# A change to a kernel

A Trainium2 kernel in raw Bass. Each change is traced through the code before it is run; then its result is given, and at the end why.

## The inputs

From the reference program:

~~~python
D_MODEL = 1024
BATCH = 1
SEQ = 128
DEPTH = 2
DEC_BATCH = 1
DEC_SEQ = 128
PAST_LEN = 128
GRID_W = 64
N_EVEN = (DEPTH + 1) // 2
N_ODD = DEPTH // 2
POOL_WINDOWS = (2, 4, 8, 16)
POOL_GROUPS = 4
POOL_GROUP_DIM = D_MODEL // 8
POOL_DIM = POOL_GROUPS * POOL_GROUP_DIM
HEAD_DIM = 64
N_Q_HEADS = (D_MODEL // 2) // HEAD_DIM
N_KV_HEADS = 2
Q_PER_KV = N_Q_HEADS // N_KV_HEADS
Q_DIM = N_Q_HEADS * HEAD_DIM
KV_DIM = N_KV_HEADS * HEAD_DIM
ATTN_WINDOW = 128
ATTN_BLOCK = 128
ATTN_SCALE = HEAD_DIM ** -0.5
ROPE_BASE = 10000.0
ROPE_AXIS_DIM = HEAD_DIM // 2
IN_AB = POOL_DIM + Q_DIM + 2 * KV_DIM
MIX_AB = POOL_DIM + Q_DIM
CONV_DIM = D_MODEL
CONV_WIDTH = 31
N_GROUPS = 4
EXPERTS_PER_GROUP = 4
N_EXPERTS = N_GROUPS * EXPERTS_PER_GROUP
TOP_K_IN_GROUP = 2
EXPERT_HIDDEN = D_MODEL // 2
EPS = 1e-6
NEG_BIG = -1e30
kernel_name = "hybrid_pool_swa_conformer_hmoe_dit_step"
~~~

The reference program's inputs, by name, type and shape:

~~~text
x_prompt: float32 [1, 128, 1024]
x_sample: float32 [1, 128, 1024]
cache_k: float32 [1, 1, 128, 2, 64]
cache_v: float32 [1, 1, 128, 2, 64]
c: float32 [1, 1024]
c_ctx: float32 [1024]
w_ada: float32 [2, 1024, 6144]
b_ada: float32 [2, 6144]
norm_mix_g: float32 [2, 1024]
norm_ffn_g: float32 [2, 1024]
w_in_ab: float32 [1, 1024, 1280]
pool_w: float32 [1, 4, 128, 128]
pool_scale: float32 [1, 512]
attn_sink: float32 [1, 8]
w_out_ab: float32 [1, 1024, 1024]
conv_w1: float32 [1, 1024, 2048]
conv_b1: float32 [1, 2048]
conv_dw: float32 [1, 31, 1024]
conv_dw_b: float32 [1, 1024]
conv_ln_g: float32 [1, 1024]
conv_ln_b: float32 [1, 1024]
conv_w2: float32 [1, 1024, 1024]
conv_b2: float32 [1, 1024]
router_grp: float32 [2, 1024, 4]
router_exp: float32 [2, 4, 1024, 4]
moe_w1: float32 [2, 16, 1024, 512]
moe_w3: float32 [2, 16, 1024, 512]
moe_w2: float32 [2, 16, 512, 1024]
final_g: float32 [1024]
~~~

## The kernel

This version passes the check below. Parts that the changes do not touch are left out, as marked.

~~~python
from contextlib import ExitStack
import numpy as np
import concourse.bass as bass
from concourse import mybir
P = 128
ALU = mybir.AluOpType
ACT = mybir.ActivationFunctionType
F32 = mybir.dt.float32
AX = mybir.AxisListType
D = 1024
DC = D // P
TG = 128
NT = 2 * TG
# ... lines 14 to 17 left out
FC = FF // P
EPS = 1e-6
SCALE = HD ** -0.5
TAPS = 31
HALF = TAPS // 2
UL = TG + 2 * HALF
# ... lines 24 to 32 stand in the diff
LIMIT = CAP + 0.5
TW = 512
C_ID, C_ROT, C_COS, C_SIN, C_CNT, C_SEL, C_IOTA, C_UPPER = 0, 128, 256, 384, 512, 1024, 1026, 1090
C_W = 1218
# ... lines 37 to 51 stand in the diff
             w_in_ab, pool_w, pool_scale, attn_sink, w_out_ab, conv_w1, conv_b1, conv_dw, conv_dw_b,
             conv_ln_g, conv_ln_b, conv_w2, conv_b2, router_grp, router_exp, moe_w1, moe_w3, moe_w2,
             final_g, shape_consts, y_prompt, y_sample, state_k, state_v):
    with ExitStack() as ctx:
# ... lines 56 to 59 left out
        ps = ctx.enter_context(nc.psum_tensor("ps", [P, 8, 512], F32))
        psx = ps[:, 0:4, :].rearrange("p b (h t) -> p (b h) t", h=2)
        ps_part = ps[:, 7, :]
        ps_ada = ps[:, 6, 384:480].rearrange("p (m g) -> p m g", g=2)
        ps_norm = ps[:, 5, 0:NT]
        ps_rank = ps[:, 5, NT + 64:NT + 112].rearrange("p (s e) -> p s e", s=3)
        ps_logit = ps[:, 5, NT:NT + 64].rearrange("p (g j) -> p g j", g=2)
        ring = sb("ring", [P, SLOTS, DC * TW])
        cst = sb("cst", [P, C_W])
        ones = sb("ones", [P, P])
        zrow = sb("zrow", [1, 512])
        xtok = sb("xtok", [P, 2, D])
        diag = xtok[:, :, :].rearrange("p g d -> p (g d)").rearrange("p (n q) -> p n q", q=P)
        xT = sb("xT", [P, DC, NT])
        hT = sb("hT", [P, DC, NT])
        sq = sb("sq", [P, DC, NT])
        vec = sb("vec", [P, V_ROWS])
        bias = sb("bias", [P, 2, 48])
        dw = sb("dw", [P, DC, TAPS])
# ... lines 79 to 81 left out
        csil = sb("csil", [P, DC, 32])
        part = sb("part", [P, 2, TW])
# ... lines 84 to 116 left out
        upad = work[:, 0:DC * 2 * UL].rearrange("p (c g t) -> p c g t", c=DC, g=2)
        conv = work[:, 2560:2560 + DC * NT].rearrange("p (c t) -> p c t", c=DC)
# ... lines 119 to 133 left out
        rg = sb("rg", [P, 12, 2, 4])
        rs = sb("rs", [P, 12, 2])
# ... lines 136 to 144 left out
        sel = cst[:, C_SEL:C_SEL + 2]
# ... lines 146 to 149 left out
        tiles_used = sem("tiles_used")
# ... lines 151 to 163 left out
        part_ready = sem("part_ready")
        mod_done = sem("mod_done")
        diag_ready = sem("diag_ready")
        diag_used = sem("diag_used")
        dconv_done = sem("dconv_done")
        dconv_ready = sem("dconv_ready")
        mod_taken = sem("mod_taken")
# ... lines 171 to 177 left out
        s_dve = sem("s_dve")
# ... lines 179 to 196 left out
        glu_done = sem("glu_done")
        sig_ready = sem("sig_ready")
        u_ready = sem("u_ready")
        tap_done = sem("tap_done")
# ... lines 201 to 211 left out
        gexp_in = sem("gexp_in")
        gexp_out = sem("gexp_out")
# ... lines 214 to 244 left out
        def wtile(key):
            w = ring[:, TILE[key] % SLOTS, :]
            return w.rearrange("p (k n) -> p k n", k=FC if key[0] == "w2" else DC)
        def landed(eng, key):
            n = TILE[key]
            eng.wait_ge(slot_full[n % SLOTS], 16 * (n // SLOTS + 1))
        def used(eng, key):
            eng.wait_ge(tiles_used, TILE[key] + 1)
# ... lines 253 to 257 left out
        SOURCE = {
# ... lines 259 to 261 left out
            "cw1": lambda l, n: conv_w1[0, :, n * TW:(n + 1) * TW],
            "cw2": lambda l, n: conv_w2[0, :, n * TW:(n + 1) * TW],
# ... lines 264 to 267 left out
        def _(sp):
            def load(key):
                n = TILE[key]
                src = SOURCE[key[0]](key[1], key[2])
                width = src.shape[1]
                dst = ring[:, n % SLOTS, 0:DC * width].rearrange("p (k n) -> p k n", k=DC)
                if n >= SLOTS:
                    sp.wait_ge(tiles_used, n - SLOTS + 1)
                sp.dma_start(dst, src.rearrange("(k p) n -> p k n", p=P)).then_inc(slot_full[n % SLOTS], 16)
            for g, x in enumerate((x_prompt, x_sample)):
                sp.dma_start(xtok[:, g, :], x[0]).then_inc(s_x, 16)
            sp.wait_ge(small_issued, 2)
            for key in STREAM[:TILE["w1", 0, 0]]:
                load(key)
            def load_experts(l):
                first = TILE["w1", l, 0]
                with sp.Fori(0, PAIRS) as i:
                    for j, w in enumerate((moe_w1, moe_w3, moe_w2)):
                        for u in range(2):
# ... lines 287 to 289 left out
                            src = w[l, bass.ds(i * 2 + u, 1)].rearrange("o (k p) n -> p (o k) n", p=P)
                            sp.wait_ge(tiles_used, i * 6 + (n - SLOTS + 1))
                            sp.dma_start(dst, src).then_inc(slot_full[n % SLOTS], 16)
            load_experts(0)
            for key in STREAM[TILE["w2", 0, NE - 1] + 1:TILE["w1", 1, 0]]:
                load(key)
            load_experts(1)
            for g, y in enumerate((y_prompt, y_sample)):
                sp.wait_ge(out_ready[g], 2)
                sp.dma_start(y[0], xtok[:, g, :]).then_inc(s_out, 16)
            sp.wait_ge(s_out, 64)
        @block.tensor
# ... lines 302 to 327 stand in the diff
                    last = mm(dst, ones[:, :], src[:, k, :], k == 0, k == DC - 1)
                last.then_inc(done, 1)
            def norm_sums(n):
                column_sums(ps_norm, sq, sq_ready[n], lambda k: k + 1, ss_done[n])
# ... lines 332 to 343 left out
            for k in range(DC):
                nc.tensor.transpose(ps[:, 5, k * TAPS:(k + 1) * TAPS], rows_dw[:, k * P:(k + 1) * P],
                                    ident[0:TAPS, 0:TAPS])
# ... lines 347 to 349 left out
            pe.wait_ge(s_fill, 2)
            mm(ps[:, 4, 256:256 + NH], ones[0:1, :],
               sinkrow[0:1, :].rearrange("o (i r) -> o r i", r=2)).then_inc(s_vt, 1)
# ... lines 353 to 359 stand in the diff
                for m in range(4):
                    for k in range(DC):
                        if ready is not None and m == 0:
                            pe.wait_ge(ready, k + 1)
                        last = mm(out(m), w[:, k, m * P:(m + 1) * P], hT[:, k, :], k == 0, k == DC - 1)
                last.then_inc(tiles_used, 1)
            project(("in", 0, 0), lambda m: psx[:, m, :], h_ready[0])
            project(("in", 0, 1), lambda m: psx[:, 4 + m, :])
            landed(pe, LAST_IN)
            w = ring[:, TILE[LAST_IN] % SLOTS, 0:DC * 2 * P].rearrange("p (k n) -> p k n", k=DC)
            for k in range(DC):
                mm(ps[:, 4, 0:NT], w[:, k, 0:P], hT[:, k, :], k == 0, k == DC - 1)
            for k in range(DC):
                mm(ps[:, 5, 0:2 * P], hT[:, k, 0:TG], w[:, k, 0:2 * P], k == 0, k == DC - 1)
            for k in range(DC):
                last = mm(ps[:, 4, NT:NT + P], hT[:, k, TG:NT], w[:, k, P:2 * P], k == 0, k == DC - 1)
# ... lines 376 to 382 stand in the diff
            pe.wait_ge(a_ready, 1)
            pe.wait_ge(kv_ready, 1)
            pe.wait_ge(qk_ready, 2)
            for r in range(2):
                lo, hi = 64 * r, 64 * r + 64
                for i in range(4):
                    kv = (2 * i + r) // 4
                    mm(ps[:, r, i * P:(i + 1) * P], qT[lo:hi, i, 0:TG], kT[lo:hi, int(kv != r), 0:TG])
            nc_last = None
            for r in range(2):
                lo, hi = 64 * r, 64 * r + 64
                for i in range(4):
                    kv = (2 * i + r) // 4
                    at = (i % 2) * 2 * P
                    b = 2 + 2 * r + i // 2
                    mm(ps[:, b, at:at + P], qT[lo:hi, i, TG:NT], kT[lo:hi, int(kv != r), TG:NT])
# ... lines 399 to 405 stand in the diff
                last = nc.tensor.transpose(ps[:, n // 4, (n % 4) * P:(n % 4 + 1) * P], probs[:, n, :], ident)
                if n % 4 == 3:
                    last.then_inc(pt_done, 1)
            pe.wait_ge(pt_ready, 6)
            for r in range(2):
                for i in range(4):
# ... lines 412 to 414 left out
                    mm(psx[64 * r:64 * r + 64, i, 0:TG], kvctx[:, P + 64 * kv:P + 64 * kv + 64], probsT[:, h, :])
                    mm(psx[64 * r:64 * r + 64, i, TG:NT], vlat[:, v], probsT[:, 8 + 2 * h, :], True, False)
                    last = mm(psx[64 * r:64 * r + 64, i, TG:NT], cvtok[:, v], probsT[:, 9 + 2 * h, :], False, True)
            last.then_inc(pv_done, 1)
            pe.wait_ge(pooled_ready, 1)
            for m in range(4):
                last = mm(psx[:, 4 + m, :], poolw[:, m, :], apad[:, m, :, APAD:APAD + TG])
            last.then_inc(pool_done, 1)
            pe.wait_ge(mix_ready, 2)
            for n in range(2):
                key = ("out", 0, n)
                landed(pe, key)
                w = wtile(key)
                for m in range(4):
                    for k in range(DC):
                        last = mm(psx[:, 4 * n + m, :], w[:, k, m * P:(m + 1) * P], mixT[:, k, :],
                                  k == 0, k == DC - 1)
                    if m == 1:
                        last.then_inc(y_done[0], 1)
                last.then_inc(tiles_used, 1)
            norm_sums(1)
# ... lines 436 to 443 stand in the diff
                for g in range(2):
                    for k in range(DC):
                        last = nc.tensor.transpose(ps[:, 2 * g + k // 4, (k % 4) * P:(k % 4 + 1) * P],
# ... lines 447 to 452 stand in the diff
                mm(ps_rank[:, 1, :], ones[:, :], mask[:, 0, :], False, True)
                mm(ps_rank[:, 2, :], ones[:, :], mask[:, 0, :], True, False)
                mm(ps_rank[:, 2, :], ones[:, :], mask[:, 1, :], False, True).then_inc(rank_done, 1)
                pe.wait_ge(htok_ready, 4 * l + 4)
                for b in range(4):
                    mm(ps[:, b, :], zrow[0:1, 0:P], zrow[0:1, :])
# ... lines 459 to 463 left out
                with pe.Fori(0, PAIRS) as i:
# ... lines 465 to 467 left out
                    dense = pe.value_load(overflow[0:1, bass.ds(i, 1)], min_val=0, max_val=1)
                    with pe.If(dense == 0):
# ... lines 470 to 473 left out
                        for k in range(DC):
                            for g in range(2):
                                last = mm(ps[:, 4 + k // 4, (k % 4) * P:(k % 4 + 1) * P],
# ... lines 477 to 479 left out
                        for w, bank, j in ((w1, 6, 0), (w3, 7, 2)):
# ... lines 481 to 486 left out
                            for k in range(DC):
                                if j == 0 and k == 4:
                                    pe.wait_ge(hsel_hi, n + 1)
                                for u in range(2):
                                    c = slice(CAP * u, CAP * u + CAP)
                                    last = mm(ps[c, bank, :], hsel[:, k, c], w[u][:, k, :], k == 0, k == DC - 1)
                            last.then_inc(tiles_used, 2)
# ... lines 494 to 502 left out
                        for h in range(2):
                            for f in range(FC):
                                if h == 0 and f % 2 == 0:
                                    pe.wait_ge((hidT_lo, hidT_hi)[f // 2], n + 1)
                                for u in range(2):
                                    c = slice(CAP * u, CAP * u + CAP)
                                    last = mm(ps[c, 4 + h, :], hidT[:, f, c], w2[u][:, f, h * 512:(h + 1) * 512],
# ... lines 510 to 512 left out
                        last.then_inc(tiles_used, 2)
                        pe.wait_ge(ysel_lo, n + 1)
                        for m in range(DC):
# ... lines 516 to 519 left out
                            last = mm(psx[:, m, :], ysel[:, m * P:(m + 1) * P], spread, False, True)
                        last.then_inc(pair_done, 1)
                    with pe.Else():
                        pe.wait_ge(gdiag_ready, n + 1)
                        mm(ps[:, 4, :], ones[:, :], gate_diag).then_inc(gatebc_done, 1)
                        pe.wait_ge(gatebc_ready, n + 1)
                        for u in range(2):
                            tile_landed(u)
                            tile_landed(2 + u)
                            for m in range(FC):
                                for w, at in ((w1[u], 0), (w3[u], NT)):
                                    for k in range(DC):
                                        last = mm(ps[:, 4 + m, at:at + NT], w[:, k, m * P:(m + 1) * P],
# ... lines 533 to 535 left out
                            for f in range(FC):
                                pe.wait_ge(dense_act_ready, n * 2 * FC + (FC * u + f + 1))
                                for m in range(DC):
                                    last = mm(psx[:, m, :], w2[u][:, f, m * P:(m + 1) * P], dense_act[:, f, :],
                                              False, True)
                                    if f == m == 0:
                                        last.then_inc(tiles_used, 1 + 2 * u)
                        last.then_inc(pair_done, 1)
                        pe.sem_inc(spread_done, 1)
                        pe.sem_inc(gather_done, 2)
                        pe.sem_inc(turn_done, 2)
                        pe.sem_inc(ysel_done, 1)
# ... lines 548 to 554 stand in the diff
                    key = ("cw1", 1, h + j)
                    landed(pe, key)
                    w = wtile(key)
                    for m in range(4):
                        b = (4 * h + m) % 6
                        if half == 0 and 4 * h + m >= 6:
                            pe.wait_ge(u_ready, 4 * h + m - 5)
                        for k in range(DC):
                            if h == 0 and half == 0 and m == 0:
                                pe.wait_ge(h_ready[2], k + 1)
                            last = mm(ps[:, b, half * NT:(half + 1) * NT], w[:, k, m * P:(m + 1) * P],
                                      hT[:, k, :], k == 0, k == DC - 1)
# ... lines 567 to 583 stand in the diff
            column_sums(ps[:, 4, 0:NT], sq, csq_ready, lambda k: k + 1, var_done)
            for n in range(2):
                key = ("cw2", 1, n)
                landed(pe, key)
                w = wtile(key)
                for m in range(4):
                    for k in range(DC):
                        if n == 0 and m == 0:
                            pe.wait_ge(cs_ready, k + 1)
                        last = mm(psx[:, 4 * n + m, :], w[:, k, m * P:(m + 1) * P], hT[:, k, :],
# ... lines 594 to 596 left out
                last.then_inc(tiles_used, 1)
            norm_sums(3)
            moe(1, 3)
# ... lines 600 to 607 left out
        def _(act):
# ... lines 609 to 628 left out
            nc.scalar.activation(csil[:, :, 0:2].rearrange("p k g -> p g k"), vec[:, V_CCTX:V_CCTX + 2 * DC].rearrange("p (g k) -> p g k", g=2),
                                 ACT.Silu).then_inc(s_csil, 1)
            def norm_act(n, shift, meanwhile=None):
                for k in range(DC):
                    act.wait_ge(x_ready[n], k + 1)
                    nc.scalar.activation(sq[:, k, :], xT[:, k, :], ACT.Square).then_inc(sq_ready[n], 1)
                act.wait_ge(ss_done[n], 1)
                nc.scalar.activation(root[:, :], ps_norm, ACT.Sqrt, bias=eps[:, 0:1],
                                     scale=1.0 / D).then_inc(root_ready[n], 1)
                if meanwhile is not None:
                    meanwhile()
                if shift is None:
                    return
                for k in range(DC):
                    act.wait_ge(hpre_ready[n], k + 1)
                    for g in range(2):
                        last = nc.scalar.activation(hT[:, k, g * TG:(g + 1) * TG], hT[:, k, g * TG:(g + 1) * TG],
                                                    ACT.Identity, bias=mod[:, shift[0], shift[1] + k, g:g + 1])
                    last.then_inc(h_ready[n], 1)
            def take_part(keys):
                for key in keys:
                    n = ADA[key]
                    used(act, key)
                    if n >= 2:
# ... lines 653 to 659 stand in the diff
                                 psx[:, 0:4, :].rearrange("p c (g t) -> p c g t", g=2), ACT.Copy).then_inc(a_ready, 1)
            act.wait_ge(qkv_done, 1)
            nc.scalar.activation(kvctx[:, :], ps[:, 5, 0:2 * P], ACT.Copy).then_inc(kv_ready, 1)
# ... lines 663 to 669 stand in the diff
                                     bias=nmax[:, 0, h:h + 1], scale=SCALE,
                                     accum_out=rsum[:, 0, h:h + 1]).then_inc(exp_ready, 1)
            for h in range(NH):
                nc.scalar.activation(probs[:, 8 + 2 * h:10 + 2 * h, :],
                                     ps[:, 2 + h // 2, (h % 2) * NT:(h % 2 + 1) * NT].rearrange(
                                         "p (s k) -> p s k", s=2), ACT.Exp,
                                     bias=nmax[:, 1, h:h + 1], scale=SCALE,
# ... lines 677 to 683 stand in the diff
            act.wait_ge(pv_done, 1)
# ... lines 685 to 697 stand in the diff
                    n = i + l * PAIRS
                    dense = act.value_load(overflow[0:1, bass.ds(i, 1)], min_val=0, max_val=1)
                    with act.If(dense == 0):
                        act.wait_ge(gather_done, n * 2 + 1)
                        nc.scalar.activation(hsel[:, 0:4, :], ps[:, 4, :].rearrange("p (k j) -> p k j", k=4),
                                             ACT.Copy).then_inc(hsel_lo, 1)
                        act.wait_ge(tiles_used, i * 6 + (first + 2))
                        nc.scalar.activation(sil, ps[:, 6, :], ACT.Silu).then_inc(sil_ready, 1)
                        act.wait_ge(turn_done, n * 2 + 1)
                        nc.scalar.activation(hidT[:, 0:2, :], ps[:, 6, 0:2 * P].rearrange("p (f j) -> p f j", f=2),
                                             ACT.Copy).then_inc(hidT_lo, 1)
                        act.wait_ge(ysel_done, n + 1)
                        nc.scalar.activation(ysel[:, 0:512], ps[:, 4, :], ACT.Copy).then_inc(ysel_lo, 1)
                        act.sem_inc(dense_sil_ready, 2 * FC)
                    with act.Else():
# ... lines 713 to 718 left out
                                                     ACT.Silu).then_inc(dense_sil_ready, 1)
                        act.sem_inc(hsel_lo, 1)
                        act.sem_inc(sil_ready, 1)
# ... lines 722 to 739 stand in the diff
                            act.wait_ge(dconv_done, before // (TAPS + 1) + 1)
                        else:
# ... lines 742 to 751 stand in the diff
                act.wait_ge(cent_ready, k + 1)
                nc.scalar.activation(sq[:, k, :], conv[:, k, :], ACT.Square).then_inc(csq_ready, 1)
            act.wait_ge(var_done, 1)
            nc.scalar.activation(root[:, :], ps[:, 4, 0:NT], ACT.Sqrt, bias=eps[:, 0:1],
                                 scale=1.0 / D).then_inc(croot_ready, 1)
            for k in range(DC):
                act.wait_ge(cn_ready, k + 1)
                nc.scalar.activation(hT[:, k, :], conv[:, k, :], ACT.Silu, bias=vec[:, V_LNB + k:V_LNB + k + 1],
                                     scale=vec[:, V_LNG + k:V_LNG + k + 1]).then_inc(cs_ready, 1)
            for k in range(DC):
                product(act, y_done[2], "cw2", 1, k)
                nc.scalar.activation(sq[:, k, :], psx[:, k, :], ACT.Identity,
                                     bias=vec[:, V_CB2 + k:V_CB2 + k + 1]).then_inc(yb_ready, 1)
            norm_act(3, (1, 24))
            moe_act(1)
            norm_act(4, None)
            for g in range(2):
                act.wait_ge(out_t, g + 1)
                nc.scalar.activation(xtok[:, g, 0:512], ps[:, 2 * g, :], ACT.Copy).then_inc(out_ready[g], 1)
        @block.gpsimd
        def _(pool):
# ... lines 773 to 775 left out
            vrow(V_CB1, conv_b1[0])
# ... lines 777 to 786 left out
            nc.gpsimd.memset(csil[:, :, :], 0.0).then_inc(s_fill, 1)
            nc.gpsimd.memset(ones[:, :], 1.0)
# ... lines 789 to 795 left out
            for n in range(4):
# ... lines 797 to 799 left out
                nc.gpsimd.tensor_tensor(dst[:, n:4, :, 0:length], src[:, n:4, :, 0:length],
                                        src[:, n:4, :, step:step + length], ALU.add).then_inc(s_pool, 1)
                pool.wait_ge(s_pool, 3 * n + 1)
                lo = APAD - WINDOWS[n] // 2
                nc.gpsimd.tensor_tensor(mean4[:, :, :], dst[:, n, :, lo:lo + TG],
                                        icnt[:, n:n + 1, :].to_broadcast([P, 2, TG]), ALU.mult).then_inc(s_pool, 1)
# ... lines 806 to 812 left out
        def _(dve):
# ... lines 814 to 819 left out
            def take_mod(l, p0, p1):
                dve.wait_ge(mod_done, ADA["ada", l, 2 * p1 - 1] + 1)
                a, b = 8 * p0, 8 * p1
                link(V.tensor_tensor(mod[:, l, a:b, :], ps_ada[:, a:b, :],
                                     bias[:, l, a:b].unsqueeze(2).to_broadcast([P, b - a, 2]), ALU.add))
                for which, p, v in ((0, 1, V_NMIX), (1, 4, V_NFFN)):
                    if p0 <= p < p1:
                        g = vec[:, v + DC * l:v + DC * (l + 1)].unsqueeze(2).to_broadcast([P, DC, 2])
                        link(V.scalar_tensor_tensor(out=gain[:, l, which], in0=mod[:, l, 8 * p:8 * p + 8, :],
                                                    scalar=1.0, in1=g, op0=ALU.add, op1=ALU.mult))
                dve.sem_inc(mod_taken, 1)
# ... lines 831 to 852 left out
            V.tensor_copy(vec[:, :], ps[:, 4, 0:V_ROWS]).then_inc(s_vec, 1)
# ... lines 854 to 864 left out
            take_mod(0, 0, 2)
# ... lines 866 to 876 left out
            V.tensor_tensor(rt[:, 0:4, :], qT[:, :, TG:NT], cos.unsqueeze(1).to_broadcast([P, 4, TG]), ALU.mult)
            link(V.tensor_tensor(rt[:, 4, :], kT[:, 0, TG:NT], cos, ALU.mult))
            dve.wait_ge(rot_done, 1)
            V.tensor_tensor(rt2[:, 0:4, :], ps[:, 2, :].rearrange("p (c t) -> p c t", c=4),
                            sin.unsqueeze(1).to_broadcast([P, 4, TG]), ALU.mult)
            link(V.tensor_tensor(rt2[:, 4, :], ps[:, 4, 0:P], sin, ALU.mult))
            V.tensor_tensor(qT[:, :, TG:NT], rt[:, 0:4, :], rt2[:, 0:4, :], ALU.add).then_inc(qk_ready, 1)
            link(V.tensor_tensor(kT[:, 0, TG:NT], rt[:, 4, :], rt2[:, 4, :], ALU.add))
            V.tensor_copy(kT[0:64, 1, TG:NT], kT[64:128, 0, TG:NT])
            V.tensor_copy(kT[64:128, 1, TG:NT], kT[0:64, 0, TG:NT]).then_inc(qk_ready, 1)
            take_mod(0, 2, 4)
# ... lines 888 to 890 left out
            link(V.scalar_tensor_tensor(out=nmax[:, :, :], in0=smax[:, :, :], scalar=SCALE,
                                        in1=sink[:, :].unsqueeze(1).to_broadcast([P, 2, NH]),
                                        op0=ALU.mult, op1=ALU.max))
            V.tensor_scalar(nmax[:, :, :], nmax[:, :, :], -1.0, None, ALU.mult).then_inc(nmax_ready, 1)
            dve.wait_ge(nmax_ready, 1)
            V.tensor_tensor(esink[:, :, :], nmax[:, :, :], sink[:, :].unsqueeze(1).to_broadcast([P, 2, NH]),
                            ALU.add).then_inc(nmax_ready, 1)
            dve.wait_ge(exp_ready, 17)
            link(V.tensor_tensor(rden[:, :, :], rsum[:, :, :], esink[:, :, :], ALU.add))
            link(V.reciprocal(rden[:, :, :], rden[:, :, :]))
            for h in range(NH):
                last = V.tensor_scalar(probs[:, h, :], probs[:, h, :], rden[:, 0, h:h + 1], None, ALU.mult)
            last.then_inc(probs_ready, 1)
            for h in range(NH):
                last = V.tensor_scalar(probs[:, 8 + 2 * h:10 + 2 * h, :], probs[:, 8 + 2 * h:10 + 2 * h, :],
# ... lines 906 to 912 stand in the diff
                    pt_ready, 1)
            dve.wait_ge(pool_done, 1)
            for m in range(4):
                last = V.tensor_scalar(mixT[:, m, :], psx[:, 4 + m, :], vec[:, V_PSC + m:V_PSC + m + 1], None,
                                       ALU.mult)
# ... lines 918 to 920 left out
            def first_match(out, eq, a, b):
                link(V.tensor_copy(a, eq))
                link(V.tensor_tensor(a[:, :, 1:4], eq[:, :, 1:4], eq[:, :, 0:3], ALU.add))
                link(V.tensor_copy(b, a))
                link(V.tensor_tensor(b[:, :, 2:4], a[:, :, 2:4], a[:, :, 0:2], ALU.add))
                link(V.scalar_tensor_tensor(out=out, in0=b, scalar=1.0, in1=eq, op0=ALU.is_equal, op1=ALU.mult))
            def wide(v, n=4):
                return v.unsqueeze(2).to_broadcast([P, 2, n])
            def route(l):
                dve.wait_ge(route_done, l + 1)
                link(V.tensor_copy(lg[:, :, :], ps_logit[:, :, 0:20]))
                gl = lg[:, :, 16:20]
                gmax, m1, m2, gsum, t0 = rs[:, 4], rs[:, 5], rs[:, 6], rs[:, 7], rs[:, 8]
                link(V.tensor_reduce(gmax, gl, AX.X, ALU.max))
                link(V.tensor_tensor(rg[:, 0], gl, wide(gmax), ALU.subtract))
                link(V.tensor_tensor(rg[:, 2], gl, wide(gmax), ALU.is_equal))
                first_match(rg[:, 3], rg[:, 2], rg[:, 4], rg[:, 5])
                sel = rg[:, 3].unsqueeze(3).to_broadcast([P, 2, 4, 4])
                r4 = r1[:, :, :].rearrange("p g (a e) -> p g a e", a=4)
                link(V.tensor_tensor(r4, lg[:, :, 0:16].rearrange("p g (a e) -> p g a e", a=4), sel, ALU.mult))
                link(V.tensor_reduce(rg[:, 6], r4.rearrange("p g a e -> p g e a"), AX.X, ALU.add))
                link(V.tensor_reduce(m1, rg[:, 6], AX.X, ALU.max))
                link(V.tensor_tensor(rg[:, 2], rg[:, 6], wide(m1), ALU.is_equal))
                first_match(rg[:, 7], rg[:, 2], rg[:, 4], rg[:, 5])
                link(V.scalar_tensor_tensor(out=rg[:, 8], in0=rg[:, 7], scalar=-1e30, in1=rg[:, 6],
                                            op0=ALU.mult, op1=ALU.add))
                link(V.tensor_reduce(m2, rg[:, 8], AX.X, ALU.max))
                link(V.tensor_tensor(rg[:, 2], rg[:, 8], wide(m2), ALU.is_equal))
                first_match(rg[:, 9], rg[:, 2], rg[:, 4], rg[:, 5])
                link(V.tensor_tensor(rg[:, 11], rg[:, 7], rg[:, 9], ALU.add))
                V.tensor_tensor(mask[:, :, :].rearrange("p g (a e) -> p g a e", a=4), sel,
                                rg[:, 11].unsqueeze(2).to_broadcast([P, 2, 4, 4]), ALU.mult).then_inc(mask_ready, 1)
                V.tensor_tensor(rs[:, 0], m1, m1, ALU.subtract)
                V.tensor_tensor(rs[:, 1], m2, m1, ALU.subtract).then_inc(gexp_in, 1)
                dve.wait_ge(gexp_out, 2 * l + 2)
                link(V.tensor_reduce(gsum, rg[:, 1], AX.X, ALU.add))
                link(V.tensor_tensor(t0, rs[:, 2], rs[:, 3], ALU.add))
                link(V.tensor_tensor(t0, t0, gsum, ALU.mult))
                link(V.reciprocal(t0, t0))
                link(V.tensor_tensor(rs[:, 9], rs[:, 2], t0, ALU.mult))
                link(V.tensor_tensor(rs[:, 10], rs[:, 3], t0, ALU.mult))
                link(V.tensor_tensor(rg[:, 7], rg[:, 7], wide(rs[:, 9]), ALU.mult))
                link(V.tensor_tensor(rg[:, 9], rg[:, 9], wide(rs[:, 10]), ALU.mult))
# ... lines 964 to 969 stand in the diff
                V.tensor_scalar(slot[:, :, 0:NE], slot[:, :, 0:NE], -1.0, None, ALU.add)
                link(V.tensor_reduce(crowd[:, :], ps_rank[:, 2, :].rearrange("p (i u) -> p i u", u=2), AX.X, ALU.max))
                V.tensor_scalar(overflow[:, :], crowd[:, :], LIMIT, None, ALU.is_gt).then_inc(gate_ready, 1)
                dve.wait_ge(gate_ready, l + 1)
            def choose(l, i):
                shape = [P, 2, 2, CAP]
                e = slice(0, 2) if i is None else bass.ds(i * 2 + 2, 2)
                first = V.tensor_tensor(pick.rearrange("p g (u j) -> p g u j", u=2),
                                        iota.unsqueeze(1).unsqueeze(1).to_broadcast(shape),
                                        slot[:, :, e].unsqueeze(3).to_broadcast(shape), ALU.is_equal)
                first.then_inc(picked, 1)
                dve.wait_ge(picked, l * (PAIRS + 1) + 1 if i is None else i + (l * (PAIRS + 1) + 2))
                V.tensor_tensor(pick_gate.rearrange("p g (u j) -> p g u j", u=2),
                                pick.rearrange("p g (u j) -> p g u j", u=2),
                                gate[:, :, e].unsqueeze(3).to_broadcast(shape), ALU.mult).then_inc(pick_ready, 1)
            def experts(l):
                first = TILE["w1", l, 0]
                choose(l, None)
                with dve.Fori(0, PAIRS) as i:
                    n = i + l * PAIRS
                    dense = dve.value_load(overflow[0:1, bass.ds(i, 1)], min_val=0, max_val=1)
                    with dve.If(dense == 0):
# ... lines 992 to 997 left out
                        dve.wait_ge(tiles_used, i * 6 + (first + 4))
                        for h in range(2):
                            c = slice(h * 2 * P, (h + 1) * 2 * P)
                            V.tensor_tensor(hid[:, c], sil[:, c], ps[:, 7, c], ALU.mult).then_inc(hid_ready, 1)
# ... lines 1002 to 1005 left out
                        dve.wait_ge(tiles_used, i * 6 + (first + 6))
# ... lines 1007 to 1011 left out
                    with dve.Else():
                        shape = [P, 2, 2, TG]
                        V.tensor_tensor(gate_diag.rearrange("p (u g) t -> p u g t", u=2),
                                        ident.unsqueeze(1).unsqueeze(1).to_broadcast(shape),
                                        gate[:, :, bass.ds(i * 2, 2)].rearrange("p g u -> p u g").unsqueeze(
                                            3).to_broadcast(shape), ALU.mult).then_inc(gdiag_ready, 1)
# ... lines 1018 to 1021 left out
                        for u in range(2):
                            for m in range(FC):
                                turn = FC * u + m + 1
                                dve.wait_ge(dense_sil_ready, n * 2 * FC + turn)
                                V.tensor_tensor(dense_sil[:, m, :], dense_sil[:, m, :], gatebc[:, u, :],
                                                ALU.mult).then_inc(gated, 1)
                                dve.wait_ge(gated, n * 2 * FC + turn)
                                V.tensor_tensor(dense_act[:, m, :], dense_sil[:, m, :], ps[:, 4 + m, NT:2 * NT],
                                                ALU.mult).then_inc(dense_act_ready, 1)
# ... lines 1031 to 1034 left out
                        dve.sem_inc(hidT_hi, 1)
                        dve.sem_inc(ysel_hi, 1)
                dve.wait_ge(pair_done, (l + 1) * PAIRS)
# ... lines 1038 to 1044 stand in the diff
            def glu(m):
                dve.wait_ge(sig_ready, m + 1)
                V.scalar_tensor_tensor(out=upad[:, m, :, HALF:HALF + TG],
                                       in0=ps[:, m % 6, 0:NT].rearrange("p (g t) -> p g t", g=2),
# ... lines 1049 to 1075 stand in the diff
            dve.wait_ge(croot_ready, 1)
            link(V.reciprocal(rstd[:, :], root[:, :]))
            for k in range(DC):
                V.tensor_tensor(conv[:, k, :], conv[:, k, :], rstd[:, :], ALU.mult).then_inc(cn_ready, 1)
            residual(3, sq, 1, 2, lambda k: dve.wait_ge(yb_ready, k + 1))
# ... lines 1081 to 1084 left out
            norm_dve(4, lambda k, g: vec[:, V_FIN + k:V_FIN + k + 1])
# ... lines 1086 to 1088 left out
def shape_constants():
# ... lines 1090 to 1108 left out
    t[:, C_UPPER:C_UPPER + P] = np.triu(np.ones((P, P), np.float32), 1)
    for w, size in enumerate(WINDOWS):
# ... lines 1111 to 1136 left out
~~~

## The check

Each version is built for the chip and then run in the instruction-level simulator with its race detector on. The run must end, and the outputs must be finite and agree with the reference within bounds. A version can fail by a data race, a semaphore race, a deadlock, NaN or inf, wrong values, a read of memory that it has not written, or a refusal by the build. The simulator fills memory that was never written with NaN and refuses most reads of bytes that still belong to an earlier tile.

## Change 1, to the kernel above

~~~diff
--- before.py
+++ after.py
@@ -24,9 +24,11 @@
 WINDOWS = (2, 4, 8, 16)
 APAD = 8
 AL = TG + 2 * APAD
-DVE_CHUNKS = 6
-PE_CHUNKS = tuple(range(DVE_CHUNKS, DC))
+PE_CHUNKS = (0, 7)
+DVE_CHUNKS = ((1, 2, 3), (4, 5, 6))
+UNROLL = 3
 DIAGS = 16
+BLOCK = 8
 SLOTS = 6
 PAIRS = NE // 2
 CAP = 64
@@ -37,15 +39,20 @@
 V_NMIX, V_NFFN, V_FIN, V_CB1, V_DWB, V_LNG, V_LNB, V_CB2, V_PSC, V_CCTX, V_C = (
     0, 16, 32, 40, 56, 64, 72, 80, 88, 92, 100)
 V_ROWS = 108
+def ada_keys(l, *parts):
+    return [("ada", l, 2 * p + h) for p in parts for h in range(2)]
+ADA_NORM_0 = ada_keys(0, 0, 1)
+ADA_PROJ_0 = ada_keys(0, 2, 3)
+ADA_SOFTMAX_0 = ada_keys(0, 4)
+ADA_ROUTE = (ada_keys(0, 5) + ada_keys(1, 0, 1), ada_keys(1, 5))
+ADA_CONV = ada_keys(1, 2, 3, 4)
 def weight_stream():
-    ada = lambda l, parts: [("ada", l, 2 * p + h) for p in parts for h in range(2)]
     moe = lambda l: [(k, l, 2 * i + u) for i in range(PAIRS) for k in ("w1", "w3", "w2") for u in range(2)]
-    return (ada(0, (0, 1)) + [("in", 0, n) for n in range(3)] + ada(0, (2, 3, 4, 5))
-            + [("out", 0, n) for n in range(2)] + moe(0)
-            + ada(1, (0, 1)) + [("cw1", 1, n) for n in (0, 2, 1, 3)] + ada(1, (2, 3, 4, 5))
-            + [("cw2", 1, n) for n in range(2)] + moe(1))
+    return (ADA_NORM_0 + [("in", 0, n) for n in range(3)] + ADA_PROJ_0 + ADA_SOFTMAX_0
+            + [("out", 0, n) for n in range(2)] + ADA_ROUTE[0] + moe(0)
+            + [("cw1", 1, n) for n in (0, 2, 1, 3)] + ADA_CONV
+            + [("cw2", 1, n) for n in range(2)] + ADA_ROUTE[1] + moe(1))
 STREAM = weight_stream()
-ada_keys = lambda l, parts: [("ada", l, 2 * p + h) for p in parts for h in range(2)]
 ADA = {key: n for n, key in enumerate(k for k in STREAM if k[0] == "ada")}
 TILE = {key: n for n, key in enumerate(STREAM)}
 def backbone(nc, x_prompt, x_sample, cache_k, cache_v, c, c_ctx, w_ada, b_ada, norm_mix_g, norm_ffn_g,
@@ -302,26 +309,27 @@
         def _(pe):
             def mm(out, lhsT, rhs, start=True, stop=True):
                 return nc.tensor.matmul(out, lhsT, rhs, start=start, stop=stop, skip_group_check=True)
-            def ada(l, parts):
-                def turn(key):
-                    n = ADA[key]
-                    pe.wait_ge(part_ready, n + 1)
-                    for m in range(4):
-                        last = mm(ps_ada[:, 4 * key[2] + m, :], part[:, n % 2, m * P:(m + 1) * P], sel)
-                    last.then_inc(mod_done, 1)
-                keys = [("ada", l, 2 * p + h) for p in parts for h in range(2)]
+            def ada_rows(key):
+                landed(pe, key)
+                w = wtile(key)
+                if ADA[key]:
+                    pe.wait_ge(part_ready, ADA[key])
+                for k in range(DC):
+                    q = 32 * (k % 4)
+                    last = mm(ps_part[q:q + 32, :], csil[:, k, :], w[:, k, :], k < 4, k >= 4)
+                last.then_inc(tiles_used, 1)
+            def ada_turn(key):
+                n = ADA[key]
+                pe.wait_ge(part_ready, n + 1)
+                for m in range(4):
+                    last = mm(ps_ada[:, 4 * key[2] + m, :], part[:, n % 2, m * P:(m + 1) * P], sel)
+                last.then_inc(mod_done, 1)
+            def ada(keys):
                 for j, key in enumerate(keys):
-                    landed(pe, key)
-                    w = wtile(key)
-                    if ADA[key]:
-                        pe.wait_ge(part_ready, ADA[key])
-                    for k in range(DC):
-                        q = 32 * (k % 4)
-                        last = mm(ps_part[q:q + 32, :], csil[:, k, :], w[:, k, :], k < 4, k >= 4)
-                    last.then_inc(tiles_used, 1)
+                    ada_rows(key)
                     if j:
-                        turn(keys[j - 1])
-                turn(keys[-1])
+                        ada_turn(keys[j - 1])
+                ada_turn(keys[-1])
             def column_sums(dst, src, ready, count, done):
                 for k in range(DC):
                     pe.wait_ge(ready, count(k))
@@ -353,7 +361,7 @@
             pe.wait_ge(s_csil, 1)
             pe.wait_ge(s_prep, 1)
             norm_sums(0)
-            ada(0, (0, 1))
+            ada(ADA_NORM_0)
             def project(key, out, ready=None):
                 landed(pe, key)
                 w = wtile(key)
@@ -376,7 +384,7 @@
             last.then_inc(tiles_used, 1)
             pe.wait_ge(s_kv, 48)
             nc.tensor.transpose(ps[:, 4, NT + P:NT + 2 * P], cktok[:, :], ident).then_inc(qkv_done, 1)
-            ada(0, (2, 3))
+            ada(ADA_PROJ_0)
             pe.wait_ge(qraw_ready, 2)
             mm(ps[:, 2, :], rot, qT[:, :, TG:NT])
             mm(ps[:, 4, 0:P], rot, kT[:, 0, TG:NT]).then_inc(rot_done, 1)
@@ -399,7 +407,7 @@
                     nc_last = mm(ps[:, b, at + P:at + 2 * P], qT[lo:hi, i, TG:NT], ckT[lo:hi, int(kv != r), :])
             nc_last.then_inc(scores_done, 1)
             pe.wait_ge(mod_taken, 2)
-            ada(0, (4, 5))
+            ada(ADA_SOFTMAX_0)
             for n in range(24):
                 if n % 8 == 0:
                     pe.wait_ge(probs_ready, n // 8 + 1)
@@ -436,8 +444,7 @@
             def moe(l, n):
                 for k in range(DC):
                     pe.wait_ge(h_ready[n], k + 1)
-                for g in range(2):
-                    for k in range(DC):
+                    for g in range(2):
                         last = mm(ps_logit[:, g, 0:20], hT[:, k, g * TG:(g + 1) * TG],
                                   wr[:, l, k, :], k == 0, k == DC - 1)
                 last.then_inc(route_done, 1)
@@ -447,6 +454,8 @@
                                                    hT[:, k, g * TG:(g + 1) * TG], ident)
                         if k % 4 == 3:
                             last.then_inc(htok_done, 1)
+                pe.wait_ge(mod_taken, (3, 6)[l])
+                ada(ADA_ROUTE[l])
                 pe.wait_ge(mask_ready, l + 1)
                 mm(ps_rank[:, 0, :], upper, mask[:, 0, :])
                 mm(ps_rank[:, 1, :], upper, mask[:, 1, :], True, False)
@@ -548,7 +557,6 @@
                         pe.wait_ge(pair_done, n + 1)
                         pe.sem_inc(tiles_used, 2)
             moe(0, 1)
-            ada(1, (0, 1))
             norm_sums(2)
             for h in range(2):
                 for half, j in ((0, 0), (1, 2)):
@@ -567,17 +575,22 @@
                         if half and m < 3:
                             last.then_inc(glu_done, 1)
                     last.then_inc(tiles_used, 1)
-            pe.wait_ge(u_ready, DC)
-            for j, k in enumerate(PE_CHUNKS):
-                for t in range(TAPS + 1):
-                    n = j * (TAPS + 1) + t
-                    pe.wait_ge(diag_ready, n + 1)
-                    rows = upad[:, k, :, t:t + TG] if t < TAPS else ones[:, 0:1].unsqueeze(2).to_broadcast([P, 2, TG])
-                    last = mm(ps[:, j, 0:NT], diag[:, n % DIAGS, :], rows, t == 0, t == TAPS)
-                    if t < TAPS:
-                        last.then_inc(diag_used, 1)
-                last.then_inc(dconv_done, 1)
-            ada(1, (2, 3, 4, 5))
+            pe.wait_ge(mod_taken, 5)
+            for n in range(len(PE_CHUNKS) * (TAPS + 1)):
+                j, t = divmod(n, TAPS + 1)
+                k = PE_CHUNKS[j]
+                if t == 0:
+                    pe.wait_ge(u_ready, max(k + 1, 4))
+                pe.wait_ge(diag_ready, n + 1)
+                rows = upad[:, k, :, t:t + TG] if t < TAPS else ones[:, 0:1].unsqueeze(2).to_broadcast([P, 2, TG])
+                last = mm(ps[:, 2 + j, 0:NT], diag[:, n % DIAGS, :], rows, t == 0, t == TAPS)
+                last.then_inc(diag_used if t < TAPS else dconv_done, 1)
+                b = n // BLOCK
+                if n % BLOCK == BLOCK - 1 and b <= len(ADA_CONV):
+                    if b < len(ADA_CONV):
+                        ada_rows(ADA_CONV[b])
+                    if b:
+                        ada_turn(ADA_CONV[b - 1])
             pe.wait_ge(conv_ready, 1)
             pe.wait_ge(dconv_ready, len(PE_CHUNKS))
             column_sums(ps[:, 5, 0:NT], conv, conv_ready, lambda k: 1, mean_done)
@@ -653,7 +666,7 @@
                         act.wait_ge(mod_done, n - 1)
                     nc.scalar.activation(part[:, n % 2, :], ps_part, ACT.Copy).then_inc(part_ready, 1)
             act.wait_ge(s_fill, 2)
-            norm_act(0, (0, 0), lambda: take_part(ada_keys(0, (0, 1))))
+            norm_act(0, (0, 0), lambda: take_part(ADA_NORM_0))
             used(act, ("in", 0, 0))
             act.wait_ge(s_fill, 3)
             nc.scalar.activation(apad[:, :, :, APAD:APAD + TG],
@@ -663,7 +676,7 @@
             act.wait_ge(kv_ready, 1)
             act.dma_start(state_k[0, 0].rearrange("t h d -> t (h d)"), kvctx[:, 0:P]).then_inc(s_out, 16)
             act.dma_start(state_v[0, 0].rearrange("t h d -> t (h d)"), kvctx[:, P:2 * P]).then_inc(s_out, 16)
-            take_part(ada_keys(0, (2, 3)))
+            take_part(ADA_PROJ_0)
             act.wait_ge(nmax_ready, 1)
             for h in range(NH):
                 nc.scalar.activation(probs[:, h, :], ps[:, h // 4, (h % 4) * P:(h % 4 + 1) * P], ACT.Exp,
@@ -677,7 +690,7 @@
                                      accum_out=rsum[:, 1, h:h + 1]).then_inc(exp_ready, 1)
             act.wait_ge(nmax_ready, 2)
             nc.scalar.activation(esink[:, :, :], esink[:, :, :], ACT.Exp).then_inc(exp_ready, 1)
-            take_part(ada_keys(0, (4, 5)))
+            take_part(ADA_SOFTMAX_0)
             for b in (1, 3, 5):
                 act.wait_ge(pt_done, b + 1)
                 nc.scalar.activation(probsT[:, 4 * b:4 * b + 4, :], ps[:, b, :], ACT.Copy).then_inc(pt_ready, 1)
@@ -685,13 +698,14 @@
             nc.scalar.activation(mixT[:, 4:8, :], psx[:, 0:4, :], ACT.Copy).then_inc(mix_ready, 1)
             norm_act(1, (0, 24))
             def moe_act(l):
-                act.wait_ge(gexp_in, l + 1)
-                nc.scalar.activation(rs[:, 2:4, :], rs[:, 0:2, :], ACT.Exp).then_inc(gexp_out, 1)
-                nc.scalar.activation(rg[:, 1], rg[:, 0], ACT.Exp).then_inc(gexp_out, 1)
                 for b in range(4):
                     act.wait_ge(htok_done, 4 * l + b + 1)
                     nc.scalar.activation(htok[:, b // 2, (b % 2) * 512:(b % 2 + 1) * 512], ps[:, b, :],
                                          ACT.Copy).then_inc(htok_ready, 1)
+                take_part(ADA_ROUTE[l])
+                act.wait_ge(gexp_in, l + 1)
+                nc.scalar.activation(rs[:, 2:4, :], rs[:, 0:2, :], ACT.Exp).then_inc(gexp_out, 1)
+                nc.scalar.activation(rg[:, 1], rg[:, 0], ACT.Exp).then_inc(gexp_out, 1)
                 act.wait_ge(gate_ready, l + 1)
                 first = TILE["w1", l, 0]
                 with act.Fori(0, PAIRS) as i:
@@ -722,18 +736,19 @@
                         act.sem_inc(hidT_lo, 1)
                         act.sem_inc(ysel_lo, 1)
             moe_act(0)
-            take_part(ada_keys(1, (0, 1)))
             norm_act(2, (1, 0))
-            for m in range(DC):
-                if m % 4 == 3:
-                    used(act, ("cw1", 1, 2 + m // 4))
-                else:
-                    act.wait_ge(glu_done, 3 * (m // 4) + m % 4 + 1)
-                nc.scalar.activation(sq[:, m, :], ps[:, m % 6, NT:2 * NT], ACT.Sigmoid,
-                                     bias=vec[:, V_CB1 + DC + m:V_CB1 + DC + m + 1]).then_inc(sig_ready, 1)
-            for j, k in enumerate(PE_CHUNKS):
-                for t in range(TAPS + 1):
-                    n = j * (TAPS + 1) + t
+            def sigmoids(a, b):
+                for m in range(a, b):
+                    if m % 4 == 3:
+                        used(act, ("cw1", 1, 2 + m // 4))
+                    else:
+                        act.wait_ge(glu_done, 3 * (m // 4) + m % 4 + 1)
+                    nc.scalar.activation(sq[:, m, :], ps[:, m % 6, NT:2 * NT], ACT.Sigmoid,
+                                         bias=vec[:, V_CB1 + DC + m:V_CB1 + DC + m + 1]).then_inc(sig_ready, 1)
+            def diagonals(b):
+                for n in range(b * BLOCK, (b + 1) * BLOCK):
+                    j, t = divmod(n, TAPS + 1)
+                    k = PE_CHUNKS[j]
                     if n >= DIAGS:
                         before = n - DIAGS
                         if before % (TAPS + 1) == TAPS:
@@ -742,10 +757,19 @@
                             act.wait_ge(diag_used, before - before // (TAPS + 1) + 1)
                     tap = dw[:, k, t:t + 1] if t < TAPS else vec[:, V_DWB + k:V_DWB + k + 1]
                     nc.scalar.activation(diag[:, n % DIAGS, :], ident, ACT.Copy, scale=tap).then_inc(diag_ready, 1)
+            blocks = len(PE_CHUNKS) * (TAPS + 1) // BLOCK
+            sigmoids(0, 4)
+            diagonals(0)
+            diagonals(1)
+            sigmoids(4, DC)
+            for b in range(blocks):
+                if b < len(ADA_CONV):
+                    take_part(ADA_CONV[b:b + 1])
+                if b + 2 < blocks:
+                    diagonals(b + 2)
             for j, k in enumerate(PE_CHUNKS):
                 act.wait_ge(dconv_done, j + 1)
-                nc.scalar.activation(conv[:, k, :], ps[:, j, 0:NT], ACT.Copy).then_inc(dconv_ready, 1)
-            take_part(ada_keys(1, (2, 3, 4, 5)))
+                nc.scalar.activation(conv[:, k, :], ps[:, 2 + j, 0:NT], ACT.Copy).then_inc(dconv_ready, 1)
             act.wait_ge(mean_done, 1)
             nc.scalar.activation(mean[:, :], ps[:, 5, 0:NT], ACT.Copy, scale=1.0 / D).then_inc(mean_ready, 1)
             for k in range(DC):
@@ -906,7 +930,7 @@
                                        rden[:, 1, h:h + 1], None, ALU.mult)
                 if h % 4 == 3:
                     last.then_inc(probs_ready, 1)
-            take_mod(0, 4, 6)
+            take_mod(0, 4, 5)
             for b in (0, 2, 4):
                 dve.wait_ge(pt_done, b + 1)
                 V.tensor_copy(probsT[:, 4 * b:4 * b + 4, :], ps[:, b, :].rearrange("p (n k) -> p n k", n=4)).then_inc(
@@ -964,6 +988,11 @@
                 link(V.tensor_tensor(rg[:, 10], rg[:, 7], rg[:, 9], ALU.add))
                 link(V.tensor_tensor(gate[:, :, 0:NE].rearrange("p g (a e) -> p g a e", a=4), sel,
                                      rg[:, 10].unsqueeze(2).to_broadcast([P, 2, 4, 4]), ALU.mult))
+                if l == 0:
+                    take_mod(0, 5, 6)
+                    take_mod(1, 0, 2)
+                else:
+                    take_mod(1, 5, 6)
                 dve.wait_ge(rank_done, l + 1)
                 link(V.scalar_tensor_tensor(out=slot[:, :, 0:NE], in0=ps_rank[:, 0:2, :], scalar=1.0,
                                             in1=mask[:, :, :], op0=ALU.add, op1=ALU.mult))
@@ -1038,7 +1067,6 @@
             route(0)
             experts(0)
             residual(2, psx, 0, 5, lambda k: None)
-            take_mod(1, 0, 2)
             norm_dve(2, lambda k, g: gain[:, 1, 0, k, g:g + 1])
             link(V.memset(upad[:, :, :, :], 0.0))
             cv = [conv[:, k, :].rearrange("p (g t) -> p g t", g=2) for k in range(DC)]
@@ -1049,27 +1077,29 @@
                                        scalar=vec[:, V_CB1 + m:V_CB1 + m + 1],
                                        in1=sq[:, m, :].rearrange("p (g t) -> p g t", g=2),
                                        op0=ALU.add, op1=ALU.mult).then_inc(u_ready, 1)
-            def convolve(a, b):
-                dve.wait_ge(u_ready, b)
-                base, n = TAPS * a, b - a
-                for k in range(a, b):
+            def convolve(r):
+                chunks = DVE_CHUNKS[r]
+                base, n = TAPS * len(chunks) * r, len(chunks)
+                for k in chunks:
                     V.tensor_scalar(cv[k], upad[:, k, :, 0:TG], dw[:, k, 0:1], vec[:, V_DWB + k:V_DWB + k + 1],
                                     ALU.mult, ALU.add).then_inc(tap_done, 1)
-                with dve.Fori(1, TAPS) as t:
-                    for k in range(a, b):
-                        dve.wait_ge(tap_done, t * n + (base + k - a + 1 - n))
-                        V.scalar_tensor_tensor(out=cv[k], in0=upad[:, k, :, bass.ds(t, TG)],
-                                               scalar=dw[:, k, bass.ds(t, 1)], in1=cv[k],
-                                               op0=ALU.mult, op1=ALU.add).then_inc(tap_done, 1)
-                dve.wait_ge(tap_done, TAPS * b)
+                with dve.Fori(0, (TAPS - 1) // UNROLL) as i:
+                    for s in range(UNROLL):
+                        tap = i * UNROLL + (s + 1)
+                        for j, k in enumerate(chunks):
+                            dve.wait_ge(tap_done, i * (UNROLL * n) + (base + s * n + j + 1))
+                            V.scalar_tensor_tensor(out=cv[k], in0=upad[:, k, :, bass.ds(tap, TG)],
+                                                   scalar=dw[:, k, bass.ds(tap, 1)], in1=cv[k],
+                                                   op0=ALU.mult, op1=ALU.add).then_inc(tap_done, 1)
+                dve.wait_ge(tap_done, base + TAPS * n)
             for m in range(4):
                 glu(m)
-            convolve(0, 4)
+            convolve(0)
             for m in range(4, DC):
                 glu(m)
-            convolve(4, DVE_CHUNKS)
+            convolve(1)
             dve.sem_inc(conv_ready, 1)
-            take_mod(1, 2, 6)
+            take_mod(1, 2, 5)
             dve.wait_ge(mean_ready, 1)
             for k in range(DC):
                 V.tensor_tensor(conv[:, k, :], conv[:, k, :], mean[:, :], ALU.subtract).then_inc(cent_ready, 1)
~~~

### Trace

1. Hunks in order.
- Constants: `PE_CHUNKS = (0, 7)`, two DVE triples, `UNROLL`, `BLOCK`.
- Key lists and `STREAM` order: `ADA_*` groups; tiles are renumbered.
- PE `ada` is split into `ada_rows` (bank 7, `tiles_used`) and `ada_turn` (bank 6, `mod_done`).
- `ada(...)` calls are renamed; softmax now covers part 4 only.
- `moe`: the logit loop has k outside g (bank 5); `ada(ADA_ROUTE[l])` follows after a wait on `mod_taken`.
- PE conv: banks 2 and 3, interleaved with `ADA_CONV`.
- ACT: `take_part` calls move, exps go after the htok copies, `sigmoids`/`diagonals` blocks are added.
- DVE: `take_mod` is split as (0,4,5), (0,5,6), (1,0,2), (1,2,5), (1,5,6).
- DVE `convolve(r)`: `Fori` unrolled by 3; the wait on `u_ready` is removed.

2. Does the tile order still match PE consumption? The key order is norm 0..3, in, proj 4..7, softmax 8,9, out, route 10..15, experts, cw1 (0,2,1,3), conv 16..21, cw2, route 22,23, experts. PE issues them in the same order: `("cw1", 1, h + j)` gives 0,2,1,3. `wtile` and `landed` both derive from `TILE`. The slot computation in `load_experts` is left out. The numbering agrees.

3. Do the `mod_taken` counts fit? The `take_mod` calls reach 1 (0,0,2), 2 (0,2,4), 3 (0,4,5), 4 (0,5,6), 5 (1,0,2), 6 (1,2,5), 7. PE waits for 2, 3, 5 and 6. Each count is produced by a call that does not depend on the waiting PE step. For route 0: PE finishes logits and transposes, ACT copies htok, then takes parts 10..15, then performs the exps; DVE waits on `gexp_out`. No cycle arises.

4. The logit loop:
`for g in range(2): last = mm(ps_logit[:, g, 0:20], ..., k == 0, k == DC - 1)` now sits inside k. Both g are in bank 5, columns NT.. and NT+32.., all 128 partitions. Trips run by hand:
- k=0, g=0: start, writes h chunk 0.
- k=0, g=1: start. The Trainium skill's PSUM page says a first matmul clears the written bits of the whole 2 KiB bank over its quadrants, so the g=0 bits are cleared.
- k=1, g=0: no start, bits clear, so it overwrites; chunk 0 is lost.
- k=1, g=1: bits set, it adds. Chunks 2..7 add normally.

The prompt's router logits therefore lack 128 of 1024 features. They are finite but wrong, so routing and gates of the prompt tokens are wrong. This is certain on every schedule, but visible only at the final comparison.

5. Does splitting `take_mod` leave bank 6 safe? PE runs `ada(ADA_ROUTE[0])` as one run of six keys, 10..15, with turns writing bank 6. DVE does `take_mod(0, 5, 6)`, which waits `mod_done >= 12` and reads `ps_ada[:, 40:48, :]` in bank 6.

Which other order exists? DVE has passed `gexp_out`, which follows ACT's copy of part 15. ACT's take of 15 waited for `mod_done >= 14` and for the rows of key 15. PE's `ada_turn` for key 14 comes after those rows, and that for key 15 after `part_ready` 16. Neither is ordered before the DVE read, since only 12 is awaited.

So a PE write and a DVE read of one bank, all quadrants, have nothing ordering them. The skill's PSUM page says such a pair collides even at disjoint columns. Timing probably puts the turn first (two exps and several DVE ops intervene), so an overlap in time is doubtful, but no semaphore gives the order.

6. `convolve` was opened by `dve.wait_ge(u_ready, b)`; the new body has none. DVE issues glu(0..3), each writing `upad[:, m, :, HALF:HALF + TG]` with `.then_inc(u_ready, 1)`, then at once `V.tensor_scalar(cv[k], upad[:, k, :, 0:TG], ...)` for k=1,2,3.

Does anything else order them? glu(3) waits `sig_ready` 4. That sigmoid waits for cw1 tile 2, which PE finishes at h=0, before any `u_ready` wait. So glu(3)'s write is ordered before chunk 3's read only by issue order.

The skill's VectorE page states that the drain does not make a same-engine read-after-write safe without a semaphore. The surrounding code waits for such pairs: `dve.wait_ge(picked, ...)`, `dve.wait_ge(gated, ...)`, and `tap_done` even with other chunks between. Chunks 4,5,6 in `convolve(1)` have the same opening: glu(4..7), then an immediate read. This is a read-after-write with no order in it.

7. Are the tap counts right? r=0: base 0, n=3; the three first taps make `tap_done` 3. i=0,s=0,j=0 waits 1, its own chunk's first tap. i=0,s=1,j=0 waits 4, tap 2. i=5,s=1,j=2: 45+3+3=51, tap 17, whose previous increment is 16*3+3=51. i=9,s=2,j=2: 81+6+3=90, tap 30, the last. The final wait is 93. For r=1, base is 93. The counts close.

8. PE conv at n=0 waits `u_ready` 4: glu 0..3 have read banks 2 and 3, and cw1's later m reuse only banks 4,5,0,1. n=32 waits 8. Banks 2 and 3 are free.

Diagonals: n=16 waits `diag_used` 1; n=47 has before=31, so it waits `dconv_done` 1; n=63 waits `diag_used` 47, before=47. Block 1 rows wait `part_ready` 17, which ACT gives at b=0 before diagonals 16..23. At b=6 only the sixth turn is made; b=7 adds none. No deadlock here.

ACT's copies of banks 2 and 3 follow `dconv_done`. PE waits `dconv_ready` 2 before the means, and `mean_ready` passes that to DVE.

9. Weighing. The removed `u_ready` wait leaves DVE reads of `upad` unordered with the writes just issued, and bank 6 is also shared without order in `route(0)`. Both are found by a race detector during the run. The overwritten logit chunk is certain, but is seen only when outputs are compared at the end. The forecast is a data race reported first, with wrong values the alternative should the detector accept these pairs.

Verdict before the run: it fails with a data race (chance of passing: 4 in 100).

### Result

The version failed with a data race.

~~~text
PsumBankConflict: PSUM bank conflict (core 0): DVE READ(ps) and the earlier PE WRITE(ps) both use PSUM bank 6, partitions 0-31, and nothing orders them: the earlier instruction is PE instruction #502 and engine DVE is only synchronized with PE instructions through #494.
Prior Instruction I-825 :  PE Matmult out=[dt.float32@ps_set+3486:[[4096, 128], [1, 2]]] in=[dt.float32@cst_set+1024:[[1218, 128], [1, 2]], dt.float32@part_set+896:[[1024, 128], [1, 128]]] start_tensor_calc=True stop_tensor_calc=True tile_size=(128, 128) tile_position=(0, 0)  update:S[mod_done]++1
Current Instruction I-3216 : DVE TensorTensor wait:S[mod_done]>=12 out=[dt.float32@mod_set+80:[[192, 128], [1, 16]]] in=[dt.float32@ps_set+3536:[[4096, 128], [1, 16]], dt.float32@bias_set+40:[[96, 128], [1, 8], [0, 2]]] op=AluOpType.add  update:S[s_dve]++1
~~~

## Trying a fix

Step 5 found it: PE #502, offset 3486, is key 15's last turn; DVE, waiting for 12, knows PE only through #494. Taking `take_mod(1, 0, 2)` first supplies the wait for 16. Steps 4 and 6 name two more faults, mended too: the logit starts and the missing `u_ready` wait.

~~~diff
--- before.py
+++ after.py
@@ -443,7 +443,8 @@
             norm_sums(1)
             def moe(l, n):
-                for k in range(DC):
-                    pe.wait_ge(h_ready[n], k + 1)
-                    for g in range(2):
+                for g in range(2):
+                    for k in range(DC):
+                        if g == 0:
+                            pe.wait_ge(h_ready[n], k + 1)
                         last = mm(ps_logit[:, g, 0:20], hT[:, k, g * TG:(g + 1) * TG],
                                   wr[:, l, k, :], k == 0, k == DC - 1)
@@ -990,6 +991,6 @@
                                      rg[:, 10].unsqueeze(2).to_broadcast([P, 2, 4, 4]), ALU.mult))
                 if l == 0:
+                    take_mod(1, 0, 2)
                     take_mod(0, 5, 6)
-                    take_mod(1, 0, 2)
                 else:
                     take_mod(1, 5, 6)
@@ -1080,4 +1081,5 @@
             def convolve(r):
                 chunks = DVE_CHUNKS[r]
+                dve.wait_ge(u_ready, 4 * r + 4)
                 base, n = TAPS * len(chunks) * r, len(chunks)
                 for k in chunks:
~~~

A count of 16 covers every turn of the route run, so both reads of bank 6 follow PE's writes; PE needs no DVE step for those turns, and `mod_taken` still reaches 5. Each logit group now closes before the next starts, and `u_ready` 4 and 8 are reached by the preceding `glu` calls. No cycle arises. A fault in left-out lines or in the new tap loop remains the main risk. Chance of passing: 85 in 100.

The patched version passed the check.

The run confirms that the bank 6 pair is ordered; the patched version was not run on a chip. PE #502 is the last matmul of key 15's only turn. The swap cures the fault and gives up draining part 5 during the last two turns. "PE needs no DVE step for those turns" is too strong: `mod_taken` 3 precedes the run, though DVE gives it earlier. Sample logits now wait for all prompt logits; neither that hunk nor the `u_ready` wait was tested alone.

## Why change 1 failed

The check's message shows the rule: accesses by two engines to one PSUM bank in the same 32 partitions need an order. Before the change each `take_mod` waited for the last key of the run that PE had issued; the split broke that for `take_mod(0, 5, 6)`.

The Trainium skill's PSUM page says that such accesses collide only if simultaneous in a shared quadrant, and then corrupt reads. An overlap on a chip is possible but unproven.

The trace in hindsight. The forecast of a data race was right, and step 5 decided it. Steps 3 and 7, on the `mod_taken` and tap counts, hold.

Step 2 left the slots in `load_experts` open, as unprinted. Step 4's lost logit chunk was not run to a comparison, but it follows from the PSUM page's clearing rule; the patched version closes one group before the other starts.

Step 6's missing order was not reported by a run either; the patched version waits for `u_ready` 4 and 8. Step 9's claim that the detector finds both pairs is therefore unproven. Nor is a stale read on a chip shown: other DVE instructions stand between each of those writes and the read of its chunk. Its pass does not show that either hunk was needed: the failing run confirms only the bank 6 doubt.

To carry over. When one run of PE writes to a PSUM bank is drained by several partial reads, check that each read is ordered against every write of the run to that bank in the same 32 partitions, not just against those to the columns it needs. Either the read waits for the last of these writes, or the later writes wait for the read.
